# A change to a kernel

A Trainium2 kernel in raw Bass. Each change is traced through the code before it is run; then its result is given, and at the end why.

## The inputs

From the reference program:

~~~python
D_MODEL = 1024
BATCH = 1
SEQ = 512
DEPTH = 2
HEAD_DIM = 64
BLOCK = 128
EPS = 1e-6
FOX_HEADS = 4
MLA_HEADS = 4
MLA_Q_RANK = 256
MLA_KV_RANK = 128
MLA_NOPE_DIM = 64
MLA_ROPE_DIM = 32
MLA_V_DIM = 64
ROPE_THETA = 10000.0
SWA_HEADS = 4
SWA_KV_HEADS = 2
WINDOW = 128
DSA_HEADS = 4
DSA_IDX_HEADS = 8
DSA_IDX_DIM = 32
DSA_TOPK_MAX = 256
N_ALIBI = SWA_HEADS + DSA_HEADS
N_EXPERTS = 16
N_GROUPS = 4
EXPERTS_PER_GROUP = N_EXPERTS // N_GROUPS
TOP_K_EXPERTS = 2
D_EXPERT = 256
IN_SIZES = (
    FOX_HEADS * HEAD_DIM, FOX_HEADS * HEAD_DIM, FOX_HEADS * HEAD_DIM, FOX_HEADS,
    MLA_Q_RANK, MLA_KV_RANK, MLA_ROPE_DIM,
    SWA_HEADS * HEAD_DIM, SWA_KV_HEADS * HEAD_DIM, SWA_KV_HEADS * HEAD_DIM,
    DSA_HEADS * HEAD_DIM, HEAD_DIM, HEAD_DIM,
    DSA_IDX_HEADS * DSA_IDX_DIM, DSA_IDX_DIM, DSA_IDX_HEADS,
)
N_IN = sum(IN_SIZES)
D_MIX = FOX_HEADS * HEAD_DIM + MLA_HEADS * MLA_V_DIM + SWA_HEADS * HEAD_DIM + DSA_HEADS * HEAD_DIM
def setup_inputs(seed: int = 0) -> dict:
    key = jax.random.key(seed)
    ks = jax.random.split(key, 24)
    f32 = jnp.float32
    nrm = lambda k, shape, s: jax.random.normal(k, shape, f32) * s
    D = D_MODEL
    return {
        'x': nrm(ks[0], (BATCH, SEQ, D), 1.0),
        'c': nrm(ks[1], (BATCH, D), 1.0),
        'w_ada': nrm(ks[2], (DEPTH, D, 6 * D), 0.5 * D ** -0.5),
        'b_ada': nrm(ks[3], (DEPTH, 6 * D), 0.02),
        'g_norm1': 1.0 + nrm(ks[4], (DEPTH, D), 0.02),
        'w_in': nrm(ks[5], (DEPTH, D, N_IN), D ** -0.5),
        'b_forget': 1.0 + nrm(ks[6], (DEPTH, FOX_HEADS), 0.1),
        'g_q_mla': 1.0 + nrm(ks[7], (DEPTH, MLA_Q_RANK), 0.02),
        'w_q_up': nrm(ks[8], (DEPTH, MLA_Q_RANK, MLA_HEADS * (MLA_NOPE_DIM + MLA_ROPE_DIM)), MLA_Q_RANK ** -0.5),
        'g_kv_mla': 1.0 + nrm(ks[9], (DEPTH, MLA_KV_RANK), 0.02),
        'w_kv_up': nrm(ks[10], (DEPTH, MLA_KV_RANK, MLA_HEADS * (MLA_NOPE_DIM + MLA_V_DIM)), MLA_KV_RANK ** -0.5),
        'sinks': nrm(ks[11], (DEPTH, SWA_HEADS), 0.5),
        'w_out': nrm(ks[12], (DEPTH, D_MIX, D), D_MIX ** -0.5),
        'g_norm2': 1.0 + nrm(ks[13], (DEPTH, D), 0.02),
        'w_router': nrm(ks[14], (D, N_EXPERTS), D ** -0.5),
        'b_router': nrm(ks[15], (N_EXPERTS,), 0.01),
        'w_gate': nrm(ks[16], (DEPTH, N_EXPERTS, D, D_EXPERT), D ** -0.5),
        'w_up': nrm(ks[17], (DEPTH, N_EXPERTS, D, D_EXPERT), D ** -0.5),
        'w_down': nrm(ks[18], (DEPTH, N_EXPERTS, D_EXPERT, D), D_EXPERT ** -0.5),
        'g_final': 1.0 + nrm(ks[19], (D,), 0.02),
    }
def setup_inputs(seed=0):
    import zlib
    import numpy as np
    out = dict(_drawn_inputs(seed))
    spreads = {}
    factors = {'g_norm1': 2.819,
     'b_forget': 3.225,
     'g_q_mla': 8.0,
     'g_kv_mla': 4.598,
     'g_final': 8.053,
     'sinks': 8.0}
    for name, (base, spread) in spreads.items():
        noise = np.random.default_rng([zlib.crc32(name.encode()), seed]).standard_normal(out[name].shape)
        drawn = base * np.exp(spread * noise) if base else spread * noise
        out[name] = __import__('jax').numpy.asarray(drawn.astype(out[name].dtype))
    for name, factor in factors.items():
        out[name] = (out[name] * factor).astype(out[name].dtype)
    return out
~~~

## The kernel

This version passes the check below. Parts that the changes do not touch are left out, as marked.

~~~python
import concourse.bass as bass
from concourse import mybir
import numpy as np
F32 = mybir.dt.float32
I32 = mybir.dt.int32
ALU = mybir.AluOpType
ACT = mybir.ActivationFunctionType
AX = mybir.AxisListType
P = 128
SEQ, D, DEPTH = 512, 1024, 2
TT = SEQ // P
KT = D // P
HD = 64
HEADS = 4
# ... lines 15 to 31 left out
ROUNDS = 3
MAX_TILES = NE + 8
OTHERS = MAX_TILES - NE
GROUPS = "ABCD"
UNITS = [(g, i, h) for g in GROUPS for i in range(TT) for h in range(HEADS)]
def keys(g, i):
    if g == "C":
        return (0, P) if i == 0 else ((i - 1) * P, 2 * P)
    return 0, P * (i + 1)
def idx_jobs(i, *hosts):
    return [j for n, host in enumerate(hosts) for j in [(("idx", i, 4 * n + h), "act") for h in range(4)] + [(host, "act")]]
def h2_jobs(i):
    return [(("h2", i, 0), "act"), (("h2", i, 1), "dve")]
def plan(l):
    jobs = [(("h1", k), "act" if k % 2 else "dve") for k in range(KT)]
    jobs += [(("qi", m), "act") for m in range(2)] + [("kiwi", "act")]
    jobs += [(("qD", 0), "act"), ("wiT", "dve")]
    jobs += idx_jobs(1, ("qD", 1), "kvD")
# ... lines 50 to 58 stand in the diff
    jobs += [(("mod", 1), "dve")]
    n = len(UNITS)
    jobs += [(("S", u), "dve") for u in range(3)]
    for u in range(n):
        jobs += [(("T", u), "act" if u % 2 else "dve")]
        if u + 3 < n:
            jobs += [(("S", u + 3), "dve")]
    jobs += [(("mT", k), "act" if k % 2 else "dve") for k in range(KT)]
    for i in range(TT):
        jobs += [(("out", i, 0), "dve")]
        if i > 1:
            jobs += [(("router", i - 2), "act")]
        if i == 0:
            jobs += [(("gt1", m), "act") for m in range(2)]
        jobs += [(("out", i, 1), "dve")]
# ... lines 74 to 82 stand in the diff
    q = np.arange(P)[:, None]
    c = np.arange(SEQ)[None, :]
# ... lines 85 to 96 left out
        at = n if n < 4 else 6 + n - 4
        rows[0, at] = -8 * s * pos
        rows[1, at] = 8 * s
    for at in (4, 5, 10):
# ... lines 101 to 109 left out
def trunk(nc, x_in, c_in, w_ada, b_ada, g_norm1, w_in, b_forget, g_q_mla, w_q_up, g_kv_mla, w_kv_up, sinks,
          w_out, g_norm2, w_router, b_router, w_gate, w_up, w_down, g_final,
          k_causal, k_window, k_cos, k_sin, k_rows, k_ident, k_route, k_zero, out):
    def sb(name, *shape):
        return nc.alloc_sbuf_tensor(name, [P, *shape], F32)
# ... lines 115 to 119 left out
    qB, kB = sb("qB", 4, SEQ), sb("kB", 4, SEQ)
    qC, kC = sb("qC", 4, SEQ), sb("kC", 2, SEQ)
    qD, kD = sb("qD", 4, SEQ), sb("kD", SEQ)
    vA, vB, vC, vD = sb("vA", TT, 260), sb("vB", TT, 256), sb("vC", TT, 128), sb("vD", TT, 64)
    qi, ki = sb("qi", 2, SEQ), sb("ki", SEQ)
    tring = sb("tring", 4, SEQ)
    pring = sb("pring", 3, SEQ)
    wq_n, wq_r, wq_s = sb("wq_n", 2, 256), sb("wq_r", 2, 128), sb("wq_s", 2, 128)
    wk_n, wk_v = sb("wk_n", 256), sb("wk_v", 256)
    ident, ones = sb("ident", P), sb("ones", P)
    causal, window = sb("causal", SEQ), sb("window", 2 * P)
    selmask = sb("selmask", 9 * P)
    gtB = sb("gtB", D)
    modT = sb("modT", 48)
# ... lines 134 to 141 stand in the diff
    cact = small[:, 8:16]
    ss = small[:, 16:20]
# ... lines 144 to 157 left out
    iota, before, token1 = route[:, 0:P], route[:, P:2 * P], route[:, 2 * P:2 * P + 2 * TT]
    earlier = route[:, 2 * P + 2 * TT:2 * P + 2 * TT + 16].rearrange("p (a b) -> p a b", b=4)
# ... lines 160 to 196 left out
    banks = [nc.alloc_psum_tensor(f"bank{n}", [P, 512], F32) for n in range(8)]
    sem = nc.alloc_semaphore
    consts_landed, consts_set = sem("consts_landed"), sem("consts_set")
    stored = sem("stored")
    padded, rows_landed = sem("padded"), sem("rows_landed")
    c_landed, c_ready, first_bias_ready = sem("c_landed"), sem("c_ready"), sem("first_bias_ready")
    first_ada_landed, first_bada_landed = [sem(f"first_ada_landed{n}") for n in range(KT)], sem("first_bada_landed")
    x_landed, crep_ready = sem("x_landed"), sem("crep_ready")
    first_row_ready, first_rows_turned = sem("first_row_ready"), sem("first_rows_turned")
    first_used, first_turned, first_mod = sem("first_used"), sem("first_turned"), sem("first_mod")
    first_step, first_squares, first_root = sem("first_step"), sem("first_squares"), sem("first_root")
    first_rows = sem("first_rows")
    fin_rows = sem("fin_rows")
# ... lines 210 to 216 stand in the diff
    dve_step, act_step = sem("dve_step"), sem("act_step")
    squares_ready, root_ready, xhat_ready = sem("squares_ready"), sem("root_ready"), sem("xhat_ready")
    relu_used, topk_done = sem("relu_used"), sem("topk_done")
    cq_squared, latents_ready, krope_ready = sem("cq_squared"), sem("latents_ready"), sem("krope_ready")
# ... lines 221 to 230 left out
    both = range(2)
    gu_landed = [[sem(f"gu_landed{l}{n}") for n in both] for l in range(DEPTH)]
    d_landed = [[sem(f"d_landed{l}{n}") for n in both] for l in range(DEPTH)]
    idx_ready, y_cleared = [sem(f"idx_ready{l}") for l in range(DEPTH)], sem("y_cleared")
    xg_landed = [[sem(f"xg_landed{l}{n}") for n in both] for l in range(DEPTH)]
    xt_filled, xt_act, xt_dve = [[sem(f"{n}{l}") for l in range(DEPTH)] for n in ("xt_filled", "xt_act", "xt_dve")]
    gu_filled, silu_ready, hidden_ready = [[sem(f"{n}{l}") for l in range(DEPTH)] for n in ("gu_filled", "silu_ready", "hidden_ready")]
    down_filled, y_taken = [[sem(f"{n}{l}") for l in range(DEPTH)] for n in ("down_filled", "y_taken")]
    y_stored = [[sem(f"y_stored{l}{n}") for n in both] for l in range(DEPTH)]
    sp_passed, pool_passed, dve_passed, pe_passed = [sem(f"{e}_passed") for e in ("sp", "pool", "dve", "pe")]
    jobs = [(l, name, engine) for l in range(DEPTH) for name, engine in plan(l)]
    index = {(l, name): n for n, (l, name, _) in enumerate(jobs)}
    drainer = {(l, name): engine for l, name, engine in jobs}
    ordinal, count, count_of = {}, {"act": 0, "dve": 0}, []
    for l, name, engine in jobs:
# ... lines 246 to 258 left out
    def wait_bank(pe, name):
        n = index[now[0], name]
        if n >= RING:
            wait_job(pe, *jobs[n - RING][0:2])
    def slot(n, cols):
        at = (n % SLOTS) * SLOT
        return wbuf[:, at:at + KT * cols].rearrange("p (k n) -> p k n", k=KT)
    def ada_slot(b):
        at = KT * D + (b % 2) * ADA_SLOT
        return wbuf[:, at:at + ADA_SLOT]
# ... lines 269 to 280 left out
    chunk_last_job = ["kiwi", "kvD", "ckv", ("kA", 0), ("vA", 3), "kC", "vC"]
    last_unit = len(UNITS) - 1
    def pairs_of(eng):
        need(eng, routed, 1)
# ... lines 285 to 291 stand in the diff
              forget_ready: 2, forget_landed: 8 * 16, softplus_ready: 1,
              probs_ready: len(UNITS), o_filled: len(UNITS) // HEADS, o_drained: len(UNITS) // HEADS,
# ... lines 294 to 300 left out
    def need(eng, signal, n):
        eng.wait_ge(signal, now[0] * totals[signal] + n)
    with nc.Block() as block:
        @block.gpsimd
        def _(pool):
            nc.gpsimd.memset(ones[:, :], 1.0).then_inc(consts_set, 1)
            nc.gpsimd.memset(epsc, EPS).then_inc(consts_set, 1)
            nc.gpsimd.memset(onec, 1.0).then_inc(consts_set, 1)
            pool.wait_ge(consts_set, 3)
# ... lines 310 to 319 stand in the diff
                pool.sem_inc(y_taken[l], 8)
                pool.sem_inc(hidden_ready[l], 2)
# ... lines 322 to 324 left out
            for l in range(DEPTH):
                now[0] = l
                for m, name in enumerate([("cq", 0), ("cq", 1), "ckv"]):
# ... lines 328 to 333 stand in the diff
                nc.gpsimd.tensor_tensor(krS[0:32, :], krS[0:32, :], sinT[0:32, :], ALU.mult).then_inc(krope_ready, 1)
                need(pool, krope_ready, 2)
                for h in range(HEADS):
                    nc.gpsimd.tensor_tensor(kB[64:96, h, :], krT[0:32, :], krS[0:32, :], ALU.add).then_inc(krope_ready, 1)
# ... lines 338 to 365 left out
        def _(act):
# ... lines 367 to 384 left out
            nc.scalar.activation(cact, cT, ACT.Silu).then_inc(c_ready, 1)
# ... lines 386 to 389 left out
            for l in range(DEPTH):
# ... lines 391 to 433 left out
                for i in range(TT):
                    drain(("vA", i), (vA[:, i, :], bank(("vA", i))[:, 0:260]))
                wait_filled(act, "afT")
# ... lines 437 to 447 left out
                for m in range(2):
                    drain_pair(("qBn", m), qB, m)
                need(act, forget_landed, 8 * 16)
                for m in range(2):
                    drain_pair(("kBn", m), kB, m)
# ... lines 453 to 463 left out
                for u in range(len(UNITS)):
                    if u % 2:
                        n = keys(*UNITS[u][:2])[1]
                        drain(("T", u), (pring[:, u % 3, 0:n], bank(("T", u))[:, 0:n]))
# ... lines 468 to 483 left out
                def router(i):
                    wait_filled(act, ("router", i))
# ... lines 486 to 501 left out
                with act.Fori(0, pairs) as pair:
# ... lines 503 to 507 left out
                    for s in range(2):
                        act.wait_ge(gu_filled[l], pair * 2 + (s + 1))
                        nc.scalar.activation(sg[s], banks[2 + s][:, 0:256], ACT.Silu).then_inc(silu_ready[l], 1)
# ... lines 511 to 514 left out
        def _(dve):
# ... lines 516 to 520 left out
            def norm_rows(i, n, after, ready, roots=root_ready):
                dve.wait_ge(roots, n)
                after(nc.vector.reciprocal(rstd[:, i:i + 1], rstd[:, i:i + 1]))
                nc.vector.tensor_scalar(tok[:, i, :], x[:, i, :], rstd[:, i:i + 1], None, ALU.mult).then_inc(ready, 1)
# ... lines 525 to 528 left out
            def scale1():
                nc.vector.scalar_tensor_tensor(out=scaleT[:, 0:8], in0=modT[:, 8:16], scalar=1.0, in1=vecT[:, 0:8],
                                               op0=ALU.add, op1=ALU.mult).then_inc(scale1_ready, 1)
            def rank(dst, src, tmp, equal):
                full = [P, src.shape[1], 4, 4]
                tmp, equal = (a.rearrange("p (g j) -> p g j", j=16).rearrange("p g (a b) -> p g a b", b=4) for a in (tmp, equal))
                mine, other = src.unsqueeze(3).to_broadcast(full), src.unsqueeze(2).to_broadcast(full)
                nc.vector.tensor_tensor(tmp, other, mine, ALU.is_gt)
                link(nc.vector.tensor_tensor(equal, other, mine, ALU.is_equal))
                link(nc.vector.tensor_tensor(equal, equal, earlier.unsqueeze(1).to_broadcast(full), ALU.mult))
                link(nc.vector.tensor_tensor(tmp, tmp, equal, ALU.add))
# ... lines 540 to 550 stand in the diff
                                               turned.rearrange("p (j n r) -> p j n r", j=4, r=32)[:, :, :, 0],
                                               biasT[:, first:first + 16].rearrange("p (n j) -> p j n", j=4), ALU.add)
            def mod_drain(r):
                wait_filled(dve, ("mod", r))
                wait_drained(dve, "bias")
                add_bias(MOD_COL[r], bank(("mod", r))[:, :], 16 * r).then_inc(dve_drained, 1)
            dve.wait_ge(first_turned, 1)
            nc.vector.tensor_copy(biasT[:, 0:16], banks[7][:, 0:16]).then_inc(first_bias_ready, 1)
            dve.wait_ge(first_used, KT)
            nc.vector.tensor_copy(ada_row[:, :], banks[6][:, :]).then_inc(first_row_ready, 1)
            dve.wait_ge(first_bias_ready, 1)
            dve.wait_ge(first_rows_turned, 1)
            add_bias(0, banks[7][:, :], 0).then_inc(first_mod, 1)
# ... lines 564 to 566 left out
            for l in range(DEPTH):
                now[0] = l
                need(dve, scale1_ready, 1)
                for k in range(0, KT, 2):
# ... lines 571 to 576 stand in the diff
                wait_drained(dve, "wiT")
                def index_sums(i, first):
                    sc = score[:, 0:P * (i + 1)]
                    for h in range(first, first + 4):
# ... lines 581 to 583 left out
                        if h == 0:
                            nc.vector.tensor_scalar(sc, r, wi[:, i, 0:1], None, ALU.mult).then_inc(relu_used, 1)
                        else:
                            nc.vector.scalar_tensor_tensor(out=sc, in0=r, scalar=wi[:, i, h:h + 1], in1=sc,
                                                           op0=ALU.mult, op1=ALU.add).then_inc(relu_used, 1)
                        need(dve, relu_used, n + 1)
                def top(i):
# ... lines 591 to 596 left out
                    nc.vector.tensor_scalar(selmask[:, at:at + w], sc, TAKEN / 2, NEG, ALU.is_gt, ALU.mult)\
                        .then_inc(topk_done, 1)
                    need(dve, topk_done, i)
                index_sums(1, 0)
# ... lines 601 to 610 stand in the diff
                link(nc.vector.reciprocal(rq, rq))
                link(nc.vector.reciprocal(rk, rk))
                for m in range(2):
                    nc.vector.scalar_tensor_tensor(out=cqT[:, m, :], in0=cqT[:, m, :], scalar=vecT[:, 16 + m:17 + m],
# ... lines 615 to 620 stand in the diff
                link(nc.vector.tensor_tensor_scan(fg[1], fg[2], fg[3], 0.0, ALU.add, ALU.add))
                nc.vector.tensor_scalar(fg[0], fg[1], -8.0, None, ALU.mult).then_inc(forget_ready, 1)
                need(dve, forget_ready, 1)
                nc.vector.tensor_scalar(fg[1], fg[1], 8.0, None, ALU.mult).then_inc(forget_ready, 1)
                top(3)
                mod_row(1)
                need(dve, rope_landed, 32)
                wait_filled(dve, "qBr")
                nc.vector.tensor_tensor(rope1, bank("qBr")[:, :], cosT, ALU.mult).then_inc(dve_drained, 1)
                wait_filled(dve, "qBs")
                nc.vector.tensor_tensor(rope2, bank("qBs")[:, :], sinT, ALU.mult).then_inc(dve_drained, 1)
                wait_drained(dve, "qBs")
                for h in range(HEADS):
                    s = slice(32 * h, 32 * h + 32)
                    last = nc.vector.tensor_tensor(qB[64:96, h, :], rope1[s, :], rope2[s, :], ALU.add)
                last.then_inc(qrope_ready, 1)
                mod_drain(1)
                wait_drained(dve, ("mod", 1))
                nc.vector.scalar_tensor_tensor(out=scaleT[:, 8:16], in0=modT[:, 32:40], scalar=1.0, in1=vecT[:, 8:16],
                                               op0=ALU.add, op1=ALU.mult).then_inc(scale2_ready, 1)
# ... lines 641 to 654 left out
                    nc.vector.tensor_tensor_reduce(t[:, 0:n], bank(("S", u))[:, 0:n], mask, -scale,
                                                   nsink[:, h:h + 1] if g == "C" else BIG, ALU.add, ALU.min,
                                                   nmax[:, u:u + 1]).then_inc(dve_drained, 1)
# ... lines 658 to 661 left out
                for u in range(len(UNITS)):
                    if u % 2 == 0:
                        n = keys(*UNITS[u][:2])[1]
                        wait_filled(dve, ("T", u))
                        nc.vector.tensor_copy(pring[:, u % 3, 0:n], bank(("T", u))[:, 0:n]).then_inc(dve_drained, 1)
                    if u + 3 < len(UNITS):
                        scores(u + 3)
                    if u % HEADS == 0 and u > 0 or u == last_unit:
                        for og in ([u // HEADS - 1] if u < last_unit else [u // HEADS]):
                            g, i, _ = UNITS[og * HEADS]
                            at = GROUPS.index(g) * HEADS * HD
                            need(dve, o_filled, og + 1)
                            link(nc.vector.reciprocal(rsd, sums[:, og * HEADS:(og + 1) * HEADS]))
                            nc.vector.tensor_tensor(
                                tok[:, i, at:at + 256].rearrange("p (h d) -> p h d", h=HEADS),
                                banks[6 + og % 2][:, 0:256].rearrange("p (h d) -> p h d", h=HEADS),
                                rsd.unsqueeze(2).to_broadcast([P, HEADS, HD]), ALU.mult).then_inc(o_drained, 1)
                for k in range(0, KT, 2):
                    wait_filled(dve, ("mT", k))
                    nc.vector.tensor_copy(hT[:, k, :], bank(("mT", k))[:, :]).then_inc(dve_drained, 1)
                def diagonals(n, v):
                    for k in range(KT):
                        last = nc.vector.tensor_scalar(diags[n][:, k * P:(k + 1) * P], ident[:, :], v[:, k:k + 1],
                                                       None, ALU.mult)
# ... lines 686 to 691 stand in the diff
                        last = modulate2(hT[:, 4 + k, i * P:(i + 1) * P], bank(("h2", i, 1))[:, k * P:(k + 1) * P], 4 + k)
                    last.then_inc(dve_drained, 1)
                def modulate2(dst, src, k):
                    return nc.vector.tensor_scalar(dst, src, scaleT[:, 8 + k:9 + k], modT[:, 24 + k:25 + k], ALU.mult, ALU.add)
                for i in range(TT):
                    for m in range(2):
# ... lines 698 to 702 left out
                        nc.vector.tensor_tensor(tring[:, n % 2, :], bank(name)[:, :], gtB[:, m * 512:(m + 1) * 512],
                                                ALU.mult).then_inc(dve_drained, 1)
# ... lines 705 to 718 stand in the diff
                wait_drained(dve, ("router", TT - 1))
                link(nc.vector.tensor_tensor(r[1].rearrange("p (i e) -> p i e", e=NE), r[0].rearrange("p (i e) -> p i e", e=NE),
                                             brt.unsqueeze(1).to_broadcast([P, TT, NE]), ALU.add))
                rank(quads(r[2]), quads(r[1]), selmask[:, 0:256], selmask[:, 256:512])
                link(nc.vector.tensor_scalar(r[4], r[2], 2.0, None, ALU.is_lt))
                link(nc.vector.tensor_tensor(r[3], r[1], r[4], ALU.mult))
# ... lines 725 to 728 left out
                for c in range(2):
                    link(nc.vector.tensor_scalar(mk[:, c, :], r[2], float(c), None, ALU.is_equal))
                    link(nc.vector.tensor_tensor(quads(mk[:, c, :]), quads(mk[:, c, :]), best, ALU.mult))
                nc.vector.tensor_tensor(r[7], mk[:, 0, :], mk[:, 1, :], ALU.add).then_inc(chosen, 1)
                def of_choice(dst, src):
                    for c in range(2):
# ... lines 735 to 745 stand in the diff
                pos, cnt = posb[:, 0:64], posb[:, 64:80]
                more, upto, first = tiny[:, 16:32], tiny[:, 32:48], tiny[:, 48:64]
                link(nc.vector.tensor_scalar(more, cnt, float(P), None, ALU.is_gt))
                for n in (2, 3):
                    link(nc.vector.scalar_tensor_tensor(out=more, in0=cnt, scalar=float(n * P), in1=more,
                                                        op0=ALU.is_gt, op1=ALU.add))
# ... lines 752 to 772 left out
                nc.vector.tensor_tensor(in_slot, iota.unsqueeze(1).to_broadcast(slots),
                                        tiny[:, 80:88].unsqueeze(2).to_broadcast(slots), ALU.is_equal).then_inc(onehots_ready, 1)
# ... lines 775 to 797 left out
                def hidden(pair, s):
                    dve.wait_ge(silu_ready[l], pair * 2 + (s + 1))
                    nc.vector.tensor_tensor(hid[s], banks[2 + s][:, 256:512], sg[s], ALU.mult).then_inc(hidden_ready[l], 1)
                def output(pair, s, ago=0):
                    dve.wait_ge(y_stored[l][s], pair * 16 + (16 - 16 * ago))
                    dve.sem_inc(dve_passed, 1)
                    for m in range(2):
                        dve.wait_ge(down_filled[l], pair * 4 + (2 * s + m + 5 - 4 * ago))
                        nc.vector.tensor_tensor(ysb[s][:, m * 512:(m + 1) * 512], banks[4 + 2 * s + m][:, :],
                                                gtB[:, m * 512:(m + 1) * 512], ALU.mult).then_inc(y_taken[l], 1)
# ... lines 808 to 821 left out
                for i in range(TT):
                    need(dve, choice_landed[i], 32)
                    for c, y in enumerate((tok[:, i, :], hT[:, 2 * i:2 * i + 2, :].rearrange("p a n -> p (a n)"))):
                        nc.vector.scalar_tensor_tensor(out=x[:, i, :], in0=y, scalar=gates[:, c * TT + i:c * TT + i + 1],
                                                       in1=x[:, i, :], op0=ALU.mult, op1=ALU.add).then_inc(combined, 1)
# ... lines 827 to 830 left out
                if l < DEPTH - 1:
                    wait_drained(dve, ("mod", 2))
# ... lines 833 to 837 left out
            for i in range(TT):
                nc.vector.tensor_tensor(tok[:, i, :], tok[:, i, :], gtB[:, :], ALU.mult).then_inc(fin_rows, 1)
        @block.tensor
        def _(pe):
            def mm(dst, lhsT, rhs, first=True, last=True):
                return nc.tensor.matmul(dst, lhsT, rhs, start=first, stop=last)
# ... lines 844 to 850 left out
            def turn(name, parts):
                wait_bank(pe, name)
                for dst, src, size in parts:
                    last = nc.tensor.transpose(dst, src, ident[0:size, 0:size])
# ... lines 855 to 866 stand in the diff
            now[0] = 0
            pe.wait_ge(crep_ready, 1)
            for k in range(KT):
                pe.wait_ge(first_ada_landed[k], 16)
                for n in range(4):
                    last = mm(banks[6][32 * n:32 * n + 32, :], crep[:, k, :], first_slot(k)[:, n * 512:(n + 1) * 512],
                              k == 0, k == KT - 1)
                last.then_inc(first_used, 1)
                if k == KT - 3:
                    pe.wait_ge(x_landed, 2 * 16)
                    pe.wait_ge(first_bada_landed, 16)
                    nc.tensor.transpose(banks[7][:, 0:16], bada[0:16, :], ident[0:16, 0:16]).then_inc(first_turned, 1)
# ... lines 879 to 887 left out
            for l in range(DEPTH):
# ... lines 889 to 895 left out
                for k in range(KT):
                    wait_drained(pe, ("h1", k))
# ... lines 898 to 909 stand in the diff
                    for h in range(first, first + 4):
                        r = slice(32 * (h % 4), 32 * (h % 4) + 32)
                        wait_bank(pe, ("idx", i, h))
                        mm(bank(("idx", i, h))[:, 0:P * (i + 1)], qi[r, h // 4, i * P:(i + 1) * P], ki[r, 0:P * (i + 1)])\
# ... lines 914 to 941 stand in the diff
                    last = mm(bank("ssq")[:, :], ones[:, :], sqT[:, m, :], m == 0, m == 1)
                last.then_inc(psum_filled, 1)
                wait_bank(pe, "ssk")
# ... lines 945 to 951 stand in the diff
                        last = mm(bank(("vA", i))[:, 0:260], hT[:, k, i * P:(i + 1) * P], slot(4, 388)[:, k, 128:388],
# ... lines 953 to 967 stand in the diff
                    for k in range(KT):
                        last = mm(bank("vC")[:, i * P:(i + 1) * P], hT[:, k, i * P:(i + 1) * P], slot(6, 128)[:, k, :],
# ... lines 970 to 976 left out
                for m in range(2):
                    wait_bank(pe, ("kBn", m))
                    mm(bank(("kBn", m))[:, :], wk_n[:, m * P:(m + 1) * P], ckvT).then_inc(psum_filled, 1)
# ... lines 980 to 1003 left out
                def unit_values(u):
                    g, i, h = UNITS[u]
                    k0, n = keys(g, i)
                    og = u // HEADS
                    if h == 0 and og >= 2:
                        need(pe, o_drained, og - 1)
                    wait_drained(pe, ("T", u))
                    for t in range(n // P):
                        last = mm(banks[6 + og % 2][:, h * HD:(h + 1) * HD], pring[:, u % 3, t * P:(t + 1) * P],
# ... lines 1013 to 1019 stand in the diff
                need(pe, krope_ready, 2 + HEADS)
                wait_drained(pe, ("vB", 1))
                for u in range(3):
                    unit_scores(u)
                for u in range(len(UNITS)):
                    unit_turn(u)
                    if u + 3 < len(UNITS):
                        unit_scores(u + 3)
                    if u > 0:
                        unit_values(u - 1)
                unit_values(last_unit)
                need(pe, o_drained, len(UNITS) // HEADS)
                for k in range(KT):
                    turn_rows(("mT", k), k)
                def spread(name, n):
                    need(pe, diag_ready, n + 1)
                    for m in range(2):
                        wait_bank(pe, (name, m))
                        mm(bank((name, m))[:, :], ones[:, :], diags[n][:, m * 512:(m + 1) * 512]).then_inc(psum_filled, 1)
                def router(i):
                    wait_drained(pe, ("h2", i, 0))
                    wait_drained(pe, ("h2", i, 1))
                    wait_bank(pe, ("router", i))
# ... lines 1043 to 1055 left out
                for i in range(TT):
                    for m in range(2):
                        name = ("out", i, m)
                        wait_bank(pe, name)
                        for k in range(KT):
                            last = mm(bank(name)[:, :], hT[:, k, i * P:(i + 1) * P], wo[:, k, m * 512:(m + 1) * 512],
                                      k == 0, k == KT - 1)
# ... lines 1063 to 1080 stand in the diff
                mm(bank("pos")[:, 0:NE], before, sel[:, 0:NE])
                for j in range(TT):
                    last = mm(bank("pos")[:, (j + 1) * NE:(TT + 1) * NE].rearrange("p (i e) -> p i e", e=NE), ones[:, :],
                              sel[:, j * NE:(j + 1) * NE].unsqueeze(1).to_broadcast([P, TT - j, NE]), j == 0, j == TT - 1)
                    if j == 0:
                        mm(bank("pos")[:, NE:TT * NE], before, sel[:, NE:TT * NE], False, False)
# ... lines 1087 to 1138 left out
        def _(sp):
# ... lines 1140 to 1154 left out
            def load_small(l):
# ... lines 1156 to 1158 left out
                sp.dma_start(bada[32:48, :], flat_bias(min(l + 1, DEPTH - 1), 0, 16)).then_inc(small_landed, 16)
# ... lines 1160 to 1174 left out
                sp.dma_start(wk_n[:, :].rearrange("p (h e) -> p h e", h=HEADS), wkv[:, :, 0, :]).then_inc(small_landed, 16)
                sp.dma_start(wk_v[:, :].rearrange("p (h e) -> p h e", h=HEADS), wkv[:, :, 1, :]).then_inc(small_landed, 16)
# ... lines 1177 to 1194 left out
            def load_rows():
                sp.wait_ge(padded, 6)
# ... lines 1197 to 1200 left out
            sp.wait_ge(first_used, KT)
            for l in range(DEPTH):
# ... lines 1203 to 1206 left out
                def load_ada(b):
                    if b >= 2:
                        need(sp, ada_used, b - 1)
                    r, k = divmod(b, KT)
                    whose, at = (l, 2 * D + r * ADA_SLOT) if r < 2 else (l + 1, 0)
                    sp.dma_start(ada_slot(b), layer(whose, w_ada).rearrange("a k n -> (a k) n")[k * P:(k + 1) * P, at:at + ADA_SLOT])\
                        .then_inc(ada_landed[b % 2], 16)
                load_columns(l, 1)
                load_ada(0)
                load_ada(1)
# ... lines 1217 to 1242 stand in the diff
                        sp.dma_start(y_rows[(NE + n) * P:(NE + n + 1) * P, :], k_zero).then_inc(y_cleared, 16)
                need(sp, relu_used, 3 * IDX_HEADS)
# ... lines 1245 to 1266 left out
                    sp.dma_start(expert(s)[2], w_down[bass.ds(l, 1), bass.ds(e, 1)]
                                 .rearrange("a e (k p) f -> p (a e k) f", p=P)).then_inc(d_landed[l][s], 16)
# ... lines 1269 to 1276 stand in the diff
                    need(sp, scale2_ready, 1)
                    load_norm1(l + 1)
# ... lines 1279 to 1327 left out
~~~

## The check

Each version is built for the chip and then run in the instruction-level simulator with its race detector on. The run must end, and the outputs must be finite and agree with the reference within bounds. A version can fail by a data race, a semaphore race, a deadlock, NaN or inf, wrong values, a read of memory that it has not written, or a refusal by the build. The simulator fills memory that was never written with NaN and refuses most reads of bytes that still belong to an earlier tile.

## Change 1, to the kernel above

~~~diff
--- before.py
+++ after.py
@@ -50,9 +50,9 @@
     jobs += [(("cq", 0), "act"), ("vDT", "act"), (("cq", 1), "act"), ("ckv", "act")]
     jobs += [("bias", "act")]
     idx2, idx3 = idx_jobs(2, ("qA", 0), ("qA", 1)), idx_jobs(3, ("kA", 1), ("qC", 0))
-    jobs += idx2 + [(("mod", 0), "dve")]
+    jobs += idx2
     jobs += [(("kA", 0), "act"), ("ssq", "act"), ("ssk", "act")]
-    jobs += idx3[:5] + [(("vA", i), "act") for i in range(TT)] + [("afT", "act")] + idx3[5:]
+    jobs += idx3[:5] + [(("vA", i), "act") for i in range(TT)] + [("afT", "act"), (("mod", 0), "dve")] + idx3[5:]
     jobs += [(("qC", 1), "act"), ("kC", "act"), ("vC", "act")]
     jobs += [(("qBn", m), "act") for m in range(2)] + [("qBr", "dve"), ("qBs", "dve")]
     jobs += [(("kBn", m), "act") for m in range(2)] + [(("vB", m), "act") for m in range(2)]
@@ -74,9 +74,9 @@
         if i > 0:
             jobs += h2_jobs(i - 1)
     jobs += [(("gt2", m), "act") for m in range(2)] + [(("router", TT - 2), "act")]
+    jobs += h2_jobs(TT - 1) + [(("router", TT - 1), "act")]
     if l < DEPTH - 1:
         jobs += [(("mod", 2), "dve")]
-    jobs += h2_jobs(TT - 1) + [(("router", TT - 1), "act")]
     jobs += [("pos", "dve"), ("inv", "dve")]
     return jobs
 def constants():
@@ -134,8 +134,9 @@
     biasT = sb("biasT", 48)
     bada = sb("bada", P)
     ada_row = sb("ada_row", 512)
-    crep = sb("crep", KT, 32)
+    crep = ada_row[:, 0:KT * 32].rearrange("p (k m) -> p k m", m=32)
     vecT = sb("vecT", 20)
+    ada_sum = [t[:, :, :].rearrange("p h n -> p (h n)") for t in (qB, kB)]
     scaleT = sb("scaleT", 16)
     small = sb("small", 256)
     cT = small[:, 0:8]
@@ -210,7 +211,7 @@
     norm1_landed, scale1_ready = sem("norm1_landed"), sem("scale1_ready")
     small_landed, nsink_ready = sem("small_landed"), sem("nsink_ready")
     ada_landed, ada_used = [sem(f"ada_landed{n}") for n in range(2)], sem("ada_used")
-    row_ready = sem("row_ready")
+    row_ready, sum_used = sem("row_ready"), sem("sum_used")
     win_landed = [sem(f"win_landed{n}") for n in range(len(CHUNKS))]
     rope_landed, wout_landed = sem("rope_landed"), sem("wout_landed")
     psum_filled, act_drained, dve_drained = sem("psum_filled"), sem("act_drained"), sem("dve_drained")
@@ -285,7 +286,7 @@
         return eng.value_load(pairs_i[0:1, 0:1], min_val=NE // 2, max_val=MAX_TILES // 2)
     CONSTS, SMALLS = 5, 15 + 2
     totals = {norm1_landed: 16, scale1_ready: 1, scale2_ready: 1, small_landed: SMALLS * 16, ada_used: ROUNDS * KT,
-              ada_landed[0]: ROUNDS * KT // 2 * 16, ada_landed[1]: ROUNDS * KT // 2 * 16, row_ready: ROUNDS,
+              ada_landed[0]: ROUNDS * KT // 2 * 16, ada_landed[1]: ROUNDS * KT // 2 * 16, row_ready: ROUNDS, sum_used: ROUNDS, padded: 2,
               rope_landed: 32, wout_landed: 16,
               squares_ready: 2 * TT, root_ready: 2 * TT, xhat_ready: TT, relu_used: 3 * IDX_HEADS, topk_done: 3,
               cq_squared: 3, latents_ready: 1, krope_ready: 2 + HEADS, qrope_ready: 1, nsink_ready: 1,
@@ -310,10 +311,6 @@
             for n, t in enumerate((qC, kC, qD, kD, qA, kA)):
                 nc.gpsimd.memset(t[64:128, :, :] if t is not kD else kD[64:128, :], 0.0).then_inc(padded, 1)
                 pool.wait_ge(padded, n + 1)
-            pool.wait_ge(first_used, KT)
-            for n, t in enumerate((qB, kB)):
-                nc.gpsimd.memset(t[96:128, :, :], 0.0).then_inc(padded, 1)
-                pool.wait_ge(padded, n + 7)
             for l in range(DEPTH):
                 pool.sem_inc(xt_act[l], 2)
                 pool.sem_inc(xt_dve[l], 2)
@@ -328,6 +325,11 @@
                     wait_drained(pool, name)
                     src = cqT[:, m, :] if m < 2 else ckvT
                     nc.gpsimd.tensor_tensor(sqT[:, m, :], src, src, ALU.mult).then_inc(cq_squared, 1)
+                need(pool, cq_squared, 3)
+                need(pool, sum_used, 2)
+                for n, t in enumerate((qB, kB)):
+                    nc.gpsimd.memset(t[96:128, :, :], 0.0).then_inc(padded, 1)
+                    pool.wait_ge(padded, 6 + 2 * l + n + 1)
                 wait_drained(pool, "kiwi")
                 need(pool, rope_landed, 32)
                 nc.gpsimd.tensor_tensor(krT[0:32, :], krT[0:32, :], cosT[0:32, :], ALU.mult).then_inc(krope_ready, 1)
@@ -540,11 +542,20 @@
                 link(nc.vector.tensor_reduce(dst, tmp, AX.X, ALU.add))
             dve.wait_ge(c_ready, 1)
             first = [0]
-            nc.vector.tensor_copy(crep[:, :, :], cact.unsqueeze(2).to_broadcast([P, KT, 32])).then_inc(crep_ready, 1)
+            nc.vector.tensor_copy(crep, cact.unsqueeze(2).to_broadcast([P, KT, 32])).then_inc(crep_ready, 1)
             for i in range(TT):
                 norm_rows(i, i + 1, first_link, first_rows, first_root)
+            def ada_step(b):
+                need(dve, ada_landed[b % 2], 16 * (b // 2 + 1))
+                total, k = ada_sum[b // KT % 2], b % KT
+                if k == 0:
+                    nc.vector.tensor_scalar(total, ada_slot(b), cact[:, 0:1], None, ALU.mult).then_inc(ada_used, 1)
+                else:
+                    need(dve, ada_used, b)
+                    nc.vector.scalar_tensor_tensor(out=total, in0=ada_slot(b), scalar=cact[:, k:k + 1], in1=total,
+                                                   op0=ALU.mult, op1=ALU.add).then_inc(ada_used, 1)
             def mod_row(r):
-                need(dve, ada_used, KT * (r + 1))
+                need(dve, sum_used, r + 1)
                 nc.vector.tensor_copy(ada_row[:, :], banks[6 + r % 2][:, :]).then_inc(row_ready, 1)
             def add_bias(at, turned, first):
                 return nc.vector.tensor_tensor(modT[:, at:at + 16].rearrange("p (n j) -> p j n", j=4),
@@ -571,6 +582,8 @@
                     wait_filled(dve, ("h1", k))
                     nc.vector.tensor_scalar(hT[:, k, :], bank(("h1", k))[:, :], scaleT[:, k:k + 1], modT[:, k:k + 1],
                                             ALU.mult, ALU.add).then_inc(dve_drained, 1)
+                for b in range(10):
+                    ada_step(b)
                 wait_filled(dve, "wiT")
                 nc.vector.tensor_scalar(wi, bank("wiT")[:, 0:32].rearrange("p (i h) -> p i h", i=TT),
                                         (IDX_HEADS * IDX_DIM) ** -0.5, None, ALU.mult).then_inc(dve_drained, 1)
@@ -601,10 +614,11 @@
                 index_sums(1, 4)
                 dve.wait_ge(consts_landed, CONSTS * 16)
                 top(1)
+                for b in range(10, 2 * KT):
+                    ada_step(b)
                 index_sums(2, 0)
                 index_sums(2, 4)
                 mod_row(0)
-                mod_drain(0)
                 top(2)
                 index_sums(3, 0)
                 wait_drained(dve, "ssk")
@@ -615,6 +629,7 @@
                                                    in1=rq, op0=ALU.mult, op1=ALU.mult)
                 nc.vector.scalar_tensor_tensor(out=ckvT, in0=ckvT, scalar=vecT[:, 18:19], in1=rk,
                                                op0=ALU.mult, op1=ALU.mult).then_inc(latents_ready, 1)
+                mod_drain(0)
                 index_sums(3, 4)
                 wait_drained(dve, "afT")
                 need(dve, softplus_ready, 1)
@@ -686,6 +701,9 @@
                     last.then_inc(diag_ready, 1)
                 diagonals(0, modT[:, 16:24])
                 need(dve, scale2_ready, 1)
+                if l < DEPTH - 1:
+                    for b in range(2 * KT, 2 * KT + 2):
+                        ada_step(b)
                 def h2_half(i):
                     wait_filled(dve, ("h2", i, 1))
                     for k in range(4):
@@ -705,14 +723,15 @@
                         wait_drained(dve, name)
                         xs = x[:, i, m * 512:(m + 1) * 512]
                         nc.vector.tensor_tensor(xs, xs, tring[:, n % 2, :], ALU.add).then_inc(x_added, 1)
+                        if m == 0 and i < TT - 1 and l < DEPTH - 1:
+                            ada_step(2 * KT + 2 + 2 * i)
                     if i > 0:
                         h2_half(i - 1)
                     norm_rows(i, l * totals[root_ready] + i + 1, link, rows2_ready)
+                    if i < TT - 1 and l < DEPTH - 1:
+                        ada_step(2 * KT + 3 + 2 * i)
                     if i == TT - 2:
                         diagonals(1, modT[:, 40:48])
-                if l < DEPTH - 1:
-                    mod_row(2)
-                    mod_drain(2)
                 h2_half(TT - 1)
                 r = [rout[:, n, :] for n in range(8)]
                 quads = lambda a: a.rearrange("p (g e) -> p g e", e=4)
@@ -735,11 +754,15 @@
                         link(nc.vector.tensor_tensor(prod[:, c, :], mk[:, c, :], src, ALU.mult))
                     link(nc.vector.tensor_reduce(dst, prod.rearrange("p c (i e) -> p (c i) e", e=NE), AX.X, ALU.add))
                 gates, den = tiny[:, 0:8], tiny[:, 8:12]
+                if l < DEPTH - 1:
+                    mod_row(2)
                 of_choice(gates, r[0])
                 link(nc.vector.tensor_tensor(den, gates[:, 0:TT], gates[:, TT:2 * TT], ALU.add))
                 link(nc.vector.reciprocal(den, den))
                 link(nc.vector.tensor_tensor(gates[:, 0:TT], gates[:, 0:TT], den, ALU.mult))
                 nc.vector.tensor_tensor(gates[:, TT:2 * TT], gates[:, TT:2 * TT], den, ALU.mult).then_inc(gates_ready, 1)
+                if l < DEPTH - 1:
+                    mod_drain(2)
                 wait_filled(dve, "pos")
                 nc.vector.tensor_copy(posb, bank("pos")[:, 0:80]).then_inc(dve_drained, 1)
                 wait_drained(dve, "pos")
@@ -855,12 +878,11 @@
                 last.then_inc(psum_filled, 1)
             def turn_rows(name, k):
                 turn(name, [(bank(name)[:, i * P:(i + 1) * P], tok[:, i, k * P:(k + 1) * P], P) for i in range(TT)])
-            def ada_block(b):
-                need(pe, ada_landed[b % 2], 16 * (b // 2 + 1))
+            def sum_mods(r):
+                need(pe, ada_used, KT * (r + 1))
                 for n in range(4):
-                    last = mm(banks[6 + b // KT % 2][32 * n:32 * n + 32, :], crep[:, b % KT, :],
-                              ada_slot(b)[:, n * 512:(n + 1) * 512], b % KT == 0, b % KT == KT - 1)
-                last.then_inc(ada_used, 1)
+                    last = mm(banks[6 + r % 2][32 * n:32 * n + 32, :], ones[:, 0:32], ada_sum[r % 2][:, n * 512:(n + 1) * 512])
+                last.then_inc(sum_used, 1)
             def turn_mods(r):
                 need(pe, row_ready, r + 1)
                 turn(("mod", r), [(bank(("mod", r))[:, j * P:(j + 1) * P], ada_row[:, j * P:(j + 1) * P], P) for j in range(4)])
@@ -898,12 +920,9 @@
                     last = mm(bank(("qi", 0))[:, :], slot(0, CHUNKS[0][1])[:, k, 0:P], hT[:, k, :], k == 0, k == KT - 1)
                 last.then_inc(psum_filled, 1)
                 project(("qi", 1), 0, P, P)
-                ada_block(0)
                 project("kiwi", 0, 256, 104)
-                ada_block(1)
                 need(pe, win_landed[1], 16)
                 project(("qD", 0), 1, 0, P)
-                ada_block(2)
                 wait_drained(pe, "kiwi")
                 turn("wiT", [(bank("wiT")[:, i * 8:(i + 1) * 8], kiwiT[0:8, i * P:(i + 1) * P], 8) for i in range(TT)])
                 def host(name, n, at, i, first):
@@ -914,28 +933,21 @@
                             .then_inc(psum_filled, 1)
                     project(name, n, at, P)
                 host(("qD", 1), 1, P, 1, 0)
-                ada_block(3)
                 host("kvD", 1, 256, 1, 4)
                 need(pe, win_landed[2], 16)
-                ada_block(4)
                 project(("cq", 0), 2, 0, P)
-                ada_block(5)
                 wait_drained(pe, "kvD")
                 turn("vDT", [(bank("vDT")[:, i * 64:(i + 1) * 64], vdT[0:64, i * P:(i + 1) * P], 64) for i in range(TT)])
                 project(("cq", 1), 2, P, P)
-                ada_block(6)
                 project("ckv", 2, 256, P)
-                ada_block(7)
                 need(pe, small_landed, SMALLS * 16)
                 turn("bias", [(bank("bias")[:, 0:48], bada[0:48, :], 48)])
                 need(pe, win_landed[3], 16)
                 host(("qA", 0), 3, 0, 2, 0)
-                ada_block(8)
                 host(("qA", 1), 3, P, 2, 4)
-                ada_block(9)
-                turn_mods(0)
+                sum_mods(0)
+                sum_mods(1)
                 project(("kA", 0), 3, 256, P)
-                ada_block(10)
                 need(pe, cq_squared, 3)
                 wait_bank(pe, "ssq")
                 for m in range(2):
@@ -945,7 +957,6 @@
                 mm(bank("ssk")[:, :], ones[:, :], sqT[:, 2, :]).then_inc(psum_filled, 1)
                 need(pe, win_landed[4], 16)
                 host(("kA", 1), 4, 0, 3, 0)
-                ada_block(11)
                 for i in range(TT):
                     wait_bank(pe, ("vA", i))
                     for k in range(KT):
@@ -953,15 +964,12 @@
                                   k == 0, k == KT - 1)
                     last.then_inc(psum_filled, 1)
                 wait_drained(pe, ("vA", TT - 1))
-                ada_block(12)
                 turn("afT", [(bank("afT")[0:4, i * P:(i + 1) * P], vA[:, i, 256:260], P) for i in range(TT)])
+                turn_mods(0)
                 need(pe, win_landed[5], 16)
                 host(("qC", 0), 5, 0, 3, 4)
-                ada_block(13)
                 project(("qC", 1), 5, P, P)
-                ada_block(14)
                 project("kC", 5, 256, P)
-                ada_block(15)
                 need(pe, win_landed[6], 16)
                 wait_bank(pe, "vC")
                 for i in range(TT):
@@ -1013,7 +1021,7 @@
                                   V[g](h, k0 // P + t), t == 0, t == n // P - 1)
                     if h == HEADS - 1:
                         last.then_inc(o_filled, 1)
-                pe.wait_ge(padded, 8)
+                pe.wait_ge(padded, 8 + 2 * l)
                 pe.wait_ge(rows_landed, 6 * 16)
                 need(pe, forget_landed, 8 * 16)
                 need(pe, qrope_ready, 1)
@@ -1063,18 +1071,17 @@
                         last.then_inc(psum_filled, 1)
                         if m == 0 and i == 0:
                             spread("gt1", 0)
-                        if l < DEPTH - 1:
-                            ada_block(2 * KT + 2 * i + m)
                         if m == 0 and i > 1:
                             router(i - 2)
                     if i > 0:
                         h2(i - 1)
                 spread("gt2", 1)
                 router(TT - 2)
-                if l < DEPTH - 1:
-                    turn_mods(2)
                 h2(TT - 1)
                 router(TT - 1)
+                if l < DEPTH - 1:
+                    sum_mods(2)
+                    turn_mods(2)
                 need(pe, chosen, 1)
                 wait_bank(pe, "pos")
                 sel = rout[:, 7, :]
@@ -1217,26 +1224,22 @@
                 if l == 0:
                     load_constants()
                 load_ada(2)
+                load_ada(3)
                 if l == 0:
                     sp.wait_ge(first_turned, 1)
                     load_small(0)
-                load_ada(3)
+                for b in range(4, 9):
+                    load_ada(b)
                 load_in(2)
-                load_ada(4)
-                load_ada(5)
-                load_ada(6)
+                load_ada(9)
+                load_ada(10)
+                load_ada(11)
                 load_in(3)
-                load_ada(7)
-                load_ada(8)
-                load_ada(9)
+                for b in range(12, 2 * KT):
+                    load_ada(b)
                 load_in(4)
-                for b in (10, 11, 12):
-                    load_ada(b)
                 load_in(5)
-                load_ada(13)
-                load_ada(14)
                 load_in(6)
-                load_ada(15)
                 if l == 0:
                     load_rows()
                     for n in range(OTHERS):
@@ -1269,8 +1272,6 @@
                 load_gu(0, 0)
                 load_d(0, 0)
                 store_rows(TT - 1)
-                if l < DEPTH - 1:
-                    need(sp, ada_used, ROUNDS * KT)
                 load_gu(1, 1)
                 load_d(1, 1)
                 if l < DEPTH - 1:
~~~

### Trace

1. Hunks in order.
 - `plan`: `("mod", 0)` moves behind `"afT"`. `("mod", 2)` moves behind the last `"router"`.
 - Storage: `crep` becomes a view of `ada_row[:, 0:256]`. `ada_sum` is `qB` and `kB` seen as [128, 2048].
 - Semaphores: new `sum_used`, total 3; `padded` gets total 2.
 - Pool: the memsets of `qB/kB[96:128]` move into the layer loop, behind `sum_used`.
 - DVE: new `ada_step`; `mod_row` waits on `sum_used`; steps 0-9, 10-15 and 16-23 are placed in the stream; `mod_drain(0)`, `mod_row(2)` and `mod_drain(2)` move.
 - PE: `ada_block` is replaced by `sum_mods` on banks 6 and 7; `turn_mods(0)` and `turn_mods(2)` move; the padded wait becomes `8 + 2 * l`.
 - SP: load order changes; `need(sp, ada_used, ROUNDS * KT)` goes.

2. Job order against PE order. The plan gives idx2, kA0, ssq, ssk, idx(3,0..3) with kA1, vA, afT, mod0, idx(3,4..7) with qC0. PE issues `host(("qA", 1)...)`, kA0, ssq, ssk, kA1, vA, `turn("afT")`, `turn_mods(0)`, `host(("qC", 0)...)`. They match. At the tail, h2(3), router(3), mod2, pos match too. DVE drains mod0 between wiT and qBr, and mod2 before pos, as listed.

3. `crep` over `ada_row`: does a write of `ada_row` reach PE's reads? The first writer is the copy after `dve.wait_ge(first_used, KT)`, which follows the last matmul reading `crep`. No later reader is left, since `ada_block` is gone. Closed.

4. Arithmetic. For b=0 the product with `cact[:, 0:1]` is written to `qB`; b=1..7 add in place, each after `need(dve, ada_used, b)`. b=8 starts `kB`, b=15 ends it, b=16 starts `qB` again. PE's `ones[:, 0:32]` sums the 128 partitions into four 32-row groups, the layout of the old `crep` product. Shapes are M=32, N=512, one bank, start partitions 0 to 96. The Trainium skill's tensor page allows those column tiles. The scalar operands are [128,1], and both tensor inputs start at partition 0.

5. Is `ones` written before `sum_mods(0)`, which now precedes `need(pe, cq_squared, 3)`? Pool writes `ones` first, before `epsc`. The root that uses EPS leads through `first_root` to DVE's `norm_rows`, then to `ada_used`, then to PE. The exact wait in ACT is left out, but `epsc` is set after `ones` on the same queue, so a correct wait for it covers `ones`.

6. `qB/kB` against other writers. ACT's `drain_pair(("qBn", m), qB, m)` needs a PE fill issued after `sum_mods(1)`, and the page states that matmuls complete in program order. DVE's write of `qB[64:96]` waits on `"qBr"`, also later. Pool's memset has `need(pool, sum_used, 2)`, and its `kB[64:96]` writes come behind it. Layer 1's `ada_step(0)` follows `mod_row(2)`, which waited for sum_used 3, so PE's read of `qB` has ended. Round 2 starts after DVE has drained every S bank, so all score reads are over. Uses of these buffers as scratch under another name, and later reuse of `cact`, would stand in omitted lines.

7. Counts. `padded`: 6, then 7 and 8 in layer 0 (`6 + 0 + n + 1`), 9 and 10 in layer 1; PE waits 8 and 10. `sum_used`: 3 in layer 0, so layer 1 waits for 4 and 5. `ada_landed[p]`: 12 loads of 16 give 192, the total. `ada_used`: 24 in layer 0. All agree.

8. Does the early block deadlock? Step 9 needs `load_ada(9)`, behind `load_in(2)`. With `chunk_last_job`, that load would wait for chunk 0's `"kiwi"`, drained by ACT; its PE projection needs only h1 drains that DVE does before step 0. Steps 10-15 need `load_in(3)`, so `"kvD"`; idx(1,4..7) in front of it needs `relu_used` from `index_sums(1, 0)` and `(1, 4)`, both before step 10. `load_ada(b)` waits for ada_used b-1: at b=15 that is 14, reached by steps 0..13. `sum_mods(1)` needs 16, reached before `index_sums(2, 0)`. DVE's `mod_row(0)` follows the sums of i=2, which PE's `qA` hosts need. No cycle.

9. `mod_drain(0)` sits between `latents_ready` and `index_sums(3, 4)`. The turn needs afT and so vA drains by ACT, with idx(3,0..3) consumed by `index_sums(3, 0)` earlier in DVE. idx(3,4) comes after mod0 in both streams. `mod_row(1)` overwrites `ada_row` only after `mod_drain(0)` saw the transposes finished. Closed by `wait_filled`.

10. Tail. PE's `sum_mods(2)` needs ada_used 24; step 23 runs at i=2. `turn_mods(2)` needs row_ready 3, from `mod_row(2)`, which stands after the `chosen` increment and needs only sum_used 3. PE reaches `need(pe, chosen, 1)` afterwards. `mod_drain(2)` precedes pos in both. Bank 6 is free: PE waited for `o_drained`, 16.

11. Steps 18-23 now run one row earlier than the old blocks: 18 at out(0,0), before `norm_rows(0)`. Could SP issue load 18 only after `store_rows(0)`? That would be a cycle; the lines placing loads 16-23 and the first row stores are left out, so the printed text shows none.

12. The removed SP wait: `load_gu(1, 1)` may overwrite the ada slots. `store_rows(TT - 1)` precedes it; it presumably needs row 3 from `norm_rows(3)`, issued after step 23 on DVE, whose queue the page calls strict FIFO. That would order the slot reads before the load, though the body is not printed.

13. Weighing. No printed line gives a fault on any schedule. The riskiest new access is `ada_sum` over `qB/kB`; it is closed by `sum_used` for Pool and by PE order through `psum_filled` for ACT. The residual risk is the unseen placement of loads 16-23 (a hang) and unseen aliases (a race). The forecast is a pass.

Verdict before the run: it passes the check (chance of passing: 72 in 100).

### Result

The version passed the check. It also gave the right result on a Trainium2 chip.

## Why change 1 passed

A near version failed with a data race:

~~~text
RaceCondition: Serialization hazard (Pool instruction with Q7 core 6 writing SBUF partitions 96-111 then Pool instruction with Q7 core 0 writing SBUF partitions 96-111): the earlier instruction is Pool instruction #17 and engine Pool is only synchronized with Pool instructions through #13 when the current instruction issues; two Q7 cores both reading, or both writing, the same 16 SBUF partitions at the same time can corrupt data and hang the Pool engine (seen on trn2 hardware). Make the Pool engine wait for the earlier instruction's completion before it issues the current one.
Earlier instruction:
[cut]
~~~

From that version to this one (the hunks that bear on the fault; 17 others are left out):

~~~diff
--- before.py
+++ after.py
@@ -327,4 +326,5 @@
                     src = cqT[:, m, :] if m < 2 else ckvT
                     nc.gpsimd.tensor_tensor(sqT[:, m, :], src, src, ALU.mult).then_inc(cq_squared, 1)
+                need(pool, cq_squared, 3)
                 need(pool, sum_used, 2)
                 for n, t in enumerate((qB, kB)):
~~~

The place most easily broken is the pair of Pool memsets that this change moves into the layer loop. Just before them Pool issues three squarings into `sqT`, starting at partition 0 and by their operands likely 128 partitions wide, so core 6 writes 96-111. `nc.gpsimd.memset(t[96:128, :, :], 0.0)` starts at 96, so there core 0 writes 96-111. The buffers differ; the partitions do not.

`need(pool, cq_squared, 3)` makes Pool wait until all three squarings have completed. The near version lacks that line and has only `need(pool, sum_used, 2)`. That orders PE's reads of `qB` and `kB`, not Pool's squarings: PE issues `sum_mods(0)` and `sum_mods(1)` before `need(pe, cq_squared, 3)`.

Its message, core 6 then core 0 both writing 96-111, fits a squaring (#17; the text does not show which of the three) followed by the `qB` memset. It states the deciding rule: two Q7 cores must not write the same 16 partitions at once, so Pool must wait for the earlier instruction. The GPSIMD page agrees that consecutive Pool instructions are no barrier between cores.

Before the change these memsets stood ahead of the layer loop, each followed by `pool.wait_ge(padded, n + 7)`, so no squaring preceded them.

The trace in hindsight. The forecast was right, but the deciding hazard was never tested. Step 6 closes the memset with `need(pool, sum_used, 2)`, and step 13 repeats it; that covers PE's reads, yet the near version holds the same wait and raced. Step 1 leaves out the added `need(pool, cq_squared, 3)`.

Step 8 is false in "Steps 10-15 need `load_in(3)`": `load_ada(10)` and `load_ada(11)` precede it, so only 12-15 do. It also credits DVE alone with the h1 drains that `"kiwi"` needs; the plan gives the odd ones to ACT.

Steps 5, 8, 11 and 12 rest partly on left-out lines. The pass settles the doubts of 11 and 12, and unseen aliases, for the simulated run; the chip run gave the right result too.

To carry over. When a Pool instruction on a partition slice moves behind a Pool instruction with another start partition, work out which Q7 core writes each 16 partitions and look for a Pool wait on the earlier one's completion; a wait on another engine's semaphore serves only if it implies that completion.
